# A change to a kernel

A Trainium2 kernel in raw Bass. Each change is traced through the code before it is run; then its result is given, and at the end why.

## The inputs

From the reference program:

~~~python
D_MODEL = 1024
BATCH = 1
SEQ = 512
DEPTH = 2
N_MIXERS = 2
PLE_DIM = 256
CONV_DIM = D_MODEL
CONV_WIDTH = 31
HEAD_DIM = 64
HEADS_PER_GROUP = 8
DILATION_GROUPS = ((128, 1), (512, 4), (2048, 16))
N_GROUPS = len(DILATION_GROUPS)
QKV_DIM = N_GROUPS * HEADS_PER_GROUP * HEAD_DIM
ATTN_OUT_DIM = HEADS_PER_GROUP * HEAD_DIM
BLOCK = 128
ROPE_THETA = 500000.0
ROT_DIM = HEAD_DIM // 4
EPS = 1e-6
NEG_INF = -1e30
N_CONV_LAYERS = (DEPTH + 1) // 2
N_ATTN_LAYERS = DEPTH // 2
OUT_SCALE = (2.0 * DEPTH) ** -0.5
PLE_SCALE = 0.5
DEPTH_2 = 1
CHUNK = 64
ATT_HEADS = 8
ATT_KV_HEADS = 2
ATT_HEAD_DIM = 64
IDX_HEADS = 8
IDX_HEAD_DIM = 64
TOPK_MAX = 256
Q_BLOCK = 128
MLSTM_HEADS = 4
MLSTM_QK_DIM = 64
MLSTM_V_DIM = 128
CONV_WIDTH_2 = 4
MIX_A = ATT_HEADS * ATT_HEAD_DIM
MIX_B = MLSTM_HEADS * MLSTM_V_DIM
D_FF = 2816
D_IN = sum(SPLIT_WIDTHS)
_drawn_inputs = setup_inputs
def setup_inputs(seed=0):
    out = dict(first_inputs(seed))
    for name, value in second_inputs(seed + 1).items():
        if name != "x":
            out[name + "_2"] = value
    return out
def setup_inputs(seed=0):
    import zlib
    import numpy as np
    out = dict(_drawn_inputs(seed))
    spreads = {}
    factors = {'norm_g': 7.191,
     'conv_dw_b': 5.406,
     'conv_ln_g': 8.0,
     'conv_ln_b': 8.0,
     'attn_q_norm': 8.0,
     'attn_k_norm': 8.0,
     'ple_norm_g': 33.731,
     'ffn1_norm_2': 5.276,
     'mix_norm_2': 3.849,
     'q_norm_2': 94.389,
     'k_norm_2': 92.637,
     'idx_k_norm_2': 112.232,
     'conv_b_2': 28.871,
     'b_i_2': 200.0,
     'b_f_2': 39.472,
     'm_head_norm_2': 64.0,
     'ffn2_norm_2': 23.702}
    for name, (base, spread) in spreads.items():
        noise = np.random.default_rng([zlib.crc32(name.encode()), seed]).standard_normal(out[name].shape)
        drawn = base * np.exp(spread * noise) if base else spread * noise
        out[name] = __import__('jax').numpy.asarray(drawn.astype(out[name].dtype))
    for name, factor in factors.items():
        out[name] = (out[name] * factor).astype(out[name].dtype)
    return out
~~~

## The kernel

This version passes the check below. Parts that the changes do not touch are left out, as marked.

~~~python
from collections import defaultdict
from contextlib import ExitStack, contextmanager
import numpy as np
import concourse.bass as bass
from concourse import mybir
P = 128
S = 512
D = 1024
KC = D // P
RING = 4
AHEAD = 2
EPS = 1e-6
NEG = -1e30
TAKEN = -3e38
CONV_W = 31
D_FF = 2816
FF = D_FF // P
HEAD = 64
GROUPS = 3
TOPK = 128
MH = 4
NQ = S // P
# ... lines 23 to 34 left out
    PARAMS[_name] = _at
    _at += _n
# ... lines 37 to 45 stand in the diff
BARRIERS = (4,)
# ... lines 47 to 53 stand in the diff
PAD = 32
class Counts:
    def __init__(self):
        self.n, self.rate, self.i = defaultdict(int), {}, None
    def at(self, sem, off=0):
        v = self.n.get(sem, 0) + off
        if self.i is not None and self.rate.get(sem, 0):
            if v <= 0 and not isinstance(sem, str):
                raise ValueError(f"a wait in a loop against {v}: {sem.name}")
            return self.i * self.rate[sem] + v
        return v
    def up(self, sem, by=1):
        self.n[sem] = self.n.get(sem, 0) + by
        return self.at(sem)
    @contextmanager
    def repeat(self, eng, times, rates):
        before = dict(self.n)
# ... lines 71 to 82 left out
SUM_SLOT = {t + 1: n for n, t in enumerate(QK_TILES)}
ROT_SLOT = {t + 2: n for n, t in enumerate(QK_TILES)}
# ... lines 85 to 96 stand in the diff
    with ctx:
        def sb(name, shape, dt=F32):
            return ctx.enter_context(nc.sbuf_tensor(name, shape, dt))
        def sem(name):
            return ctx.enter_context(nc.semaphore(name))
        X = sb("X", [P, KC, S])
        H_hi = sb("H_hi", [P, KC, S], F32R)
        H_lo = sb("H_lo", [P, KC, S], F32R)
# ... lines 105 to 109 left out
        sq = sb("sq", [P, 2, S])
        tmp = sb("tmp", [P, 2, S])
# ... lines 112 to 115 left out
        ps = ctx.enter_context(nc.psum_tensor("ps", [P, 8, S], F32))
# ... lines 117 to 123 left out
        def scope(*specs):
            with ExitStack() as s:
                return [s.enter_context(nc.sbuf_tensor(n, sh, dt)) for n, sh, dt in specs]
        with ExitStack() as s_first:
# ... lines 128 to 137 left out
            _, _, _, rp = scope(("rp_Y", [P, KC, S], F32), ("rp_G", [P, KC, S], F32), ("rp_raw", [P, 4, S], F32),
# ... lines 139 to 146 left out
        m_hi, m_lo = scope(("m_hi", [P, KC, S], F32R), ("m_lo", [P, KC, S], F32R))
        with ExitStack() as s_mix:
            def keep(n, sh, dt):
                return s_mix.enter_context(nc.sbuf_tensor(n, sh, dt))
            yb_hi, yb_lo = keep("yb_hi", [P, 4, S], F32R), keep("yb_lo", [P, 4, S], F32R)
# ... lines 152 to 154 left out
            ds_P, ds_PT = keep("ds_P", [P, 2, S], F32), keep("ds_PT", [P, 2, S], F32)
            ds_st, ds_mx = keep("ds_st", [P, 32, 4], F32), keep("ds_mx", [P, 8], F32)
            ds_U = X
            with ExitStack() as s_ml:
                ml_U, ml_k, ml_m, ml_h, ml_EB, ml_cT = [s_ml.enter_context(nc.sbuf_tensor(n, sh, F32)) for n, sh in (
                    ("ml_U", [P, 12, S]), ("ml_k", [HEAD, MH, S]), ("ml_m", [4, 2, S]), ("ml_h", [P, S]),
                    ("ml_EB", [P, S]), ("ml_cT", [P, NQ, 4]))]
                ml_sm, ml_g = scope(("ml_sm", [P, S], F32), ("ml_g", [4, 4, S], F32))
# ... lines 163 to 170 stand in the diff
            "par_loaded", "late_loaded", "con_loaded", "ple_loaded", "mask_loaded", "pos_loaded"))
        stored, spilled, restored, x_kept, x_back = (sem(n) for n in (
            "stored", "spilled", "restored", "x_kept", "x_back"))
        hi_done = sem("hi_done")
        lo_done = sem("lo_done")
        tile_done = sem("tile_done")
        read_out = sem("read_out")
# ... lines 178 to 180 left out
        gated = sem("gated")
# ... lines 182 to 195 left out
        tmp_done = sem("tmp_done")
        split_hi = sem("split_hi")
        split_lo = sem("split_lo")
# ... lines 199 to 234 left out
        followed = {}
# ... lines 236 to 239 left out
                if v and s not in (tile_done, read_out, "prep", "tile") and s not in landed:
# ... lines 241 to 252 left out
            return ds_U[:, m - 2, :], "q_norm2"
        def mix_out(s_):
# ... lines 255 to 261 stand in the diff
            if t < IDX_TILE:
                return ml_U[:, t - 1, :]
# ... lines 264 to 266 left out
        def allowed(b):
            at = (0, 0, 2 * P, 5 * P)[b]
            return ds_acc[:, at:at + P * (b + 1)]
# ... lines 270 to 273 left out
        def attention_over(k, chunk=(), unit=()):
            for kind, sems in (("chunk", chunk), ("unit", unit)):
# ... lines 276 to 284 left out
        def _(sp):
# ... lines 286 to 295 left out
            for n in range(n_tiles // RING * RING, n_tiles + AHEAD):
                sp.wait_ge(lo_done, n - RING + 1)
                sp.dma_start(w_raw[:, n % RING, :], weights[n % N_TILES]).then_inc(landed[n % RING], 16)
            for m in range(KC):
                sp.wait_ge(read_out, READ0[LAST] + m + 1)
                sp.dma_start(out[:, m:m + 1, :], X[:, m:m + 1, :]).then_inc(stored, 16)
            sp.wait_ge(stored, 16 * KC)
        @block.gpsimd
        def _(pool):
# ... lines 305 to 320 left out
        def _(act):
            k = Counts()
            k.up(x_summed)
            def link(instr):
                instr.then_inc(act_chain, 1)
                act.wait_ge(act_chain, k.up(act_chain))
            def copy(out_ap, in_ap):
                return act.activation(out_ap, in_ap, ACT.Copy)
            def prep():
                n = k.n.get("prep", 0)
                s = n % RING
                act.wait_ge(landed[s], k.up(landed[s], 16))
                if n >= RING:
                    act.wait_ge(tile_done, k.at("prep", 1 - RING))
                copy(w_hi[:, s, :], w_raw[:, s, :]).then_inc(hi_done, 1)
                k.up("prep")
            def prep_rates(tiles, **more):
                return {"prep": tiles, **{landed[s]: 4 * tiles for s in range(RING)}}
# ... lines 339 to 374 left out
            def split(dst, src_slot=None, src=None):
                act.wait_ge(tmp_done, k.up(tmp_done))
                copy(dst, tmp[:, src_slot, :] if src is None else src).then_inc(split_hi, 1)
                k.up(split_hi)
# ... lines 379 to 519 left out
            for c in range(5):
                a = c - 1
                for j in range(SLOTS):
# ... lines 523 to 547 left out
                    if c < 4:
# ... lines 549 to 557 left out
                        else:
                            act.wait_ge(tile_done, k.at(tile_done))
                            raw = at_raw[:, 6 * (c % 2) + QK_TILES.index(j), :]
                            copy(raw, ps[:, 0, :]).then_inc(read_out, 1)
# ... lines 562 to 567 left out
            act.dma_start(pl_P1[:, :, :], spill).then_inc(restored, 16)
# ... lines 569 to 584 left out
            for t in range(13):
# ... lines 586 to 597 left out
                if 0 <= t - 4 < MH:
# ... lines 599 to 601 left out
                    copy(ml_k[:, h, :], ps[0:HEAD, 7, :]).then_inc(qk_copied, 1)
# ... lines 603 to 605 left out
                if t == 10:
                    act.wait_ge(small_turned, 2)
                    copy(ml_cT[:, :, :], ps[:, 4, 0:16].rearrange("p (b h) -> p b h", h=4)).then_inc(small_copied, 1)
                if t == 12:
                    act.wait_ge(v_turned, V0 + 1)
                    copy(ml_U[:, 4, :], ps[:, 5, :]).then_inc(v_copied, 1)
# ... lines 612 to 614 left out
                act.wait_ge(tile_done, k.up(tile_done))
                copy(first_out(t), ps[:, bank_of(k.n["prep"] - AHEAD - 1), :]).then_inc(read_out, 1)
# ... lines 617 to 630 left out
            for s_ in range(15):
                h, phase = divmod(s_, 3)
# ... lines 633 to 639 stand in the diff
                    act.wait_ge(max_made, h + 1)
                    copy(ml_NM[:, :], ps[:, 5, :])
                    act.activation(ml_EB[:, :], ps[:, 4, :], ACT.Exp).then_inc(max_copied, 1)
                    act.wait_ge(max_copied, h + 1)
                    act.wait_ge(diag_done, h + 1)
                    for b in range(NQ):
# ... lines 646 to 648 left out
                        if b < NQ - 1:
                            last = act.activation(ml_E[:, at.start + P:at.stop], ml_NM[:, P * (b + 1):S], ACT.Exp,
                                                  bias=ml_cT[:, b, h:h + 1])
                        last.then_inc(decay_done, 1)
                if s_ - 1 in HEAD_SUMS:
                    kind, _ = HEAD_SUMS[s_ - 1]
# ... lines 655 to 661 stand in the diff
                    prep()
                    act.wait_ge(tile_done, k.up(tile_done))
                    gate = MIX_TILES[s_][0] == "o"
                    act.activation(mix_out(s_), ps[:, (s_ + 1) % 2, :], ACT.Sigmoid if gate else ACT.Copy)\
                        .then_inc(read_out, 1)
                    k.up(read_out)
                    if gate:
                        logs()
                if HEAD_SUMS.get(s_ + 1, "h")[0] == "c":
                    act.wait_ge(read_out, k.at(read_out))
                    square(dsa_chunk(HEAD_SUMS[s_ + 1][1])[0])
# ... lines 673 to 693 stand in the diff
                if u >= 2:
# ... lines 695 to 723 stand in the diff
            stage_end(act, "act", k, 12)
            begin(k, 13)
# ... lines 726 to 731 left out
        def _(dve):
            k = Counts()
            k.up(x_summed)
            def link(instr):
                instr.then_inc(dve_chain, 1)
                dve.wait_ge(dve_chain, k.up(dve_chain))
            def prep():
                n = k.n.get("prep", 0)
                s = n % RING
                dve.wait_ge(hi_done, k.up(hi_done))
                dve.tensor_tensor(w_lo[:, s, :], w_raw[:, s, :], w_hi[:, s, :].bitcast(F32), ALU.subtract)\
                    .then_inc(lo_done, 1)
                k.up("prep")
            def prep_rates(tiles):
                return {"prep": tiles, hi_done: tiles}
# ... lines 747 to 751 left out
            def refine(to):
                link(dve.tensor_tensor(to[:, :], r0[:, :], r0[:, :], ALU.mult))
                link(dve.scalar_tensor_tensor(to[:, :], to[:, :], -0.5, var[:, :], ALU.mult, ALU.mult))
                dve.scalar_tensor_tensor(to[:, :], to[:, :], 1.5, r0[:, :], ALU.add, ALU.mult).then_inc(rs_done, 1)
# ... lines 756 to 773 left out
            def split_x(m, n, hi, lo, gain):
                sum_x(n)
                if hi is not None:
                    for j in range(m, m + n):
                        dve.wait_ge(split_hi, k.up(split_hi))
                        dve.scalar_tensor_tensor(lo[:, j, :], X[:, j, :], col(gain, j), hi[:, j, :].bitcast(F32),
                                                 ALU.mult, ALU.subtract).then_inc(split_lo, 1)
# ... lines 781 to 785 left out
            def split(dst, src, hi):
                dve.wait_ge(split_hi, k.up(split_hi))
                dve.tensor_tensor(dst, src, hi.bitcast(F32), ALU.subtract).then_inc(split_lo, 1)
                k.up(split_lo)
            def normed(gain):
                for c in range(KC + 1):
                    if c < KC:
                        if c >= 2:
                            dve.wait_ge(split_lo, k.at(split_lo))
# ... lines 795 to 808 left out
                    dve.tensor_tensor(tmp[:, v, :], ps[:, bank_of(k.n["prep"] - AHEAD - 1), :], rx[:, :], ALU.mult)\
# ... lines 810 to 839 left out
                        dve.tensor_tensor(sq[:, j, :], ps[:, bank_of(k.n["prep"] - AHEAD - 1), :], rx[:, :],
                                          ALU.mult).then_inc(scaled, 1)
# ... lines 842 to 844 left out
                        dve.tensor_tensor(tmp[:, j, :], ps[:, bank_of(k.n["prep"] - AHEAD - 1), :], rx[:, :],
                                          ALU.mult).then_inc(read_out, 1)
# ... lines 847 to 955 left out
            def gate(a):
                dve.wait_ge(o_done, UNITS * (a + 1))
                dve.wait_ge(gated, silus + a + 1)
                dve.tensor_tensor(tmp[:, 0, :].rearrange("p (l r) -> p r l", r=4),
                                  ps[:, 6, :].rearrange("p (r l) -> p r l", r=4),
                                  at_SG[:, a % 2, :].rearrange("p (l r) -> p r l", r=4), ALU.mult)\
                    .then_inc(tmp_done, 1)
                k.up(tmp_done)
                split(at_Yl[:, a, :], tmp[:, 0, :], at_Yh[:, a, :])
            silus = k.n[gated]
            k.up(gated, 4)
            for c in range(5):
                a = c - 1
                for j in range(SLOTS):
# ... lines 970 to 987 left out
                    if c < 4:
# ... lines 989 to 994 left out
                        if j == 9 or j % 3 == 2:
                            dve.wait_ge(tile_done, k.at(tile_done))
# ... lines 997 to 1013 left out
            for m in range(4):
# ... lines 1015 to 1017 left out
                dve.wait_ge(tile_done, k.up(tile_done))
# ... lines 1019 to 1024 left out
            ple(pl_P1, H_hi, H_lo, "ffn1")
# ... lines 1026 to 1029 left out
            begin(k, 8)
            adds_to_x(3, 0.5, None, None, None)
            stage_end(dve, "dve", k, 8)
# ... lines 1033 to 1047 stand in the diff
                    dve.wait_ge(act_out, k.up(act_out))
                    if h == 0:
                        instr = dve.tensor_scalar(acc, ds_P[:, 0, 0:P * (b + 1)], IW[:, b, 0:1], None, ALU.mult)
                    else:
                        instr = dve.scalar_tensor_tensor(acc, ds_P[:, h % 2, 0:P * (b + 1)], IW[:, b, h:h + 1], acc,
                                                         ALU.mult, ALU.add)
# ... lines 1054 to 1056 left out
            for t in range(13):
                prep()
                dve.wait_ge(read_out, k.up(read_out))
                if t == 0:
# ... lines 1061 to 1064 left out
                    dve.tensor_scalar(ml_g[:, 1, :], ml_g[:, 1, :], par[0:4, PARAMS["b_f"]:PARAMS["b_f"] + 1],
                                      None, ALU.add).then_inc(gates_in, 1)
# ... lines 1067 to 1079 left out
                if t == 4:
# ... lines 1081 to 1088 left out
                    dve.tensor_tensor(ml_m[:, 1, :], ml_m[:, 0, :], g[:, 2, :], ALU.subtract).then_inc(gates_done, 1)
# ... lines 1090 to 1096 left out
                if t - 13 in TOP_ROUNDS:
                    top_rounds(t - 13)
            k.up(pe_out, 24)
            for s_ in range(15):
# ... lines 1101 to 1109 stand in the diff
                if phase == 1 and h < MH:
                    dve.wait_ge(max_copied, h + 1)
                    for b in range(NQ):
                        instr = dve.tensor_tensor(ml_NMd[:, b, :], ml_NM[:, b * P:(b + 1) * P],
                                                  const("diag_causal"), ALU.add)
                    instr.then_inc(diag_done, 1)
                if phase == 2 and h < MH:
                    dve.wait_ge(kq_made, h + 1)
                    for b in range(NQ):
                        dve.wait_ge(decay_done, NQ * h + b + 1)
# ... lines 1120 to 1125 left out
                if s_ - 1 in HEAD_SUMS:
                    kind, m = HEAD_SUMS[s_ - 1]
# ... lines 1128 to 1133 left out
                    else:
                        link(dve.scalar_tensor_tensor(tmp[:, 0, :], ml_h[:, :], col("m_head", m), rs[:, :],
                                                      ALU.mult, ALU.mult))
                        dve.tensor_tensor(tmp[:, 1, :], tmp[:, 0, :], ml_U[:, 8 + m, :], ALU.mult)\
                            .then_inc(tmp_done, 1)
                        dve.wait_ge(tmp_done, k.up(tmp_done))
                if phase == 2 and h:
                    split(yb_lo[:, h - 1, :], tmp[:, 1, :], yb_hi[:, h - 1, :])
                if s_ in TOP_ROUNDS:
# ... lines 1143 to 1155 stand in the diff
                if u >= 2:
                    dve.wait_ge(t_done, k.up(t_done))
                dve.wait_ge(s_done, k.up(s_done))
                bias = const("diag_block") if b == 0 else allowed(b)
                link(dve.tensor_tensor_reduce(out=ds_P[:, u % 2, 0:n], in0=ps[:, 4 + u % 2, 0:n], in1=bias,
                                              scale=HEAD ** -0.5, scalar=TAKEN, op0=ALU.add, op1=ALU.max,
                                              accum_out=ds_st[:, u, 0:1]))
                dve.tensor_scalar(ds_st[:, u, 1:2], ds_st[:, u, 0:1], -1.0, None, ALU.mult).then_inc(m_done, 1)
# ... lines 1164 to 1171 stand in the diff
                if u < 31:
                    masked(u + 1)
                n = P * (units[u][2] + 1)
                dve.wait_ge(e_done, k.up(e_done))
                link(dve.reciprocal(ds_st[:, u, 3:4], ds_st[:, u, 2:3]))
# ... lines 1177 to 1186 stand in the diff
            k.up(t_done, 2)
            k.up(o_done, 32)
# ... lines 1189 to 1208 stand in the diff
            ffn_up()
            stage_end(dve, "dve", k, 13)
# ... lines 1211 to 1214 left out
        def _(pe):
            k = Counts()
            k.up(x_summed)
            def tile(groups, arriving=None, room=None):
                s = k.n.get("tile", 0) % RING
                k.up("tile")
                pe.wait_ge(lo_done, k.up(lo_done))
                for bank, first, last, blocks in groups:
                    if room is not None and bank in room:
                        pe.wait_ge(read_out, room[bank])
                    for n, (b, x_hi, x_lo) in enumerate(blocks):
                        if arriving is not None:
                            pe.wait_ge(split_lo, arriving[n])
                        wh = w_hi[:, s, b * P:(b + 1) * P]
                        wl = w_lo[:, s, b * P:(b + 1) * P]
                        for q, (w, x) in enumerate(((wh, x_hi), (wh, x_lo), (wl, x_hi))):
                            mm = pe.matmul(ps[:, bank, :], w, x, start=first and n == 0 and q == 0,
                                           stop=last and n == len(blocks) - 1 and q == 2)
                mm.then_inc(tile_done, 1)
            def arrivals(per=1):
                return [k.n[split_lo] - KC // per + 1 + n // per for n in range(KC)]
            def blocks(hi, lo, n=KC, at=0, first=0):
                return [(first + b, hi[:, at + b, :], lo[:, at + b, :]) for b in range(n)]
# ... lines 1238 to 1267 left out
            def down(first, last_pair):
                for m in range(KC):
                    pe.wait_ge(read_out, max(first if m // 2 % 2 == last_pair // 2 else first - 1, k.at(read_out, -3)))
# ... lines 1271 to 1274 left out
            def up():
                for u in range(2):
                    pe.wait_ge(read_out, k.at(read_out, -1))
                    tile([(bank_of(k.n["tile"]), True, True, blocks(H_hi, H_lo))], None if u else arrivals())
                    if u == 0:
                        norm()
                    tile([(bank_of(k.n["tile"]), True, True, blocks(H_hi, H_lo))])
                    k.up(read_out)
                with k.repeat(pe, FF // 2 - 1, {"tile": 4, lo_done: 4, read_out: 2}):
                    for u in range(2):
                        pair(H_hi, H_lo)
                k.up(split_lo, FF)
            begin(k, 0)
            pe.wait_ge(con_loaded, 16)
            for q in range(4):
                pe.wait_ge(sq_done, k.up(sq_done))
                for j in range(2):
                    mm = pe.matmul(ps[:, 7, :], ones, (sq, tmp)[q % 2][:, j, :], start=q + j == 0, stop=q + j == 4)
# ... lines 1293 to 1358 left out
            for c in range(5):
                a = c - 1
                for j in range(SLOTS):
# ... lines 1362 to 1400 left out
                    if a >= 0 and j < UNITS:
                        rows, r = slice(HEAD * (j // 4), HEAD * (j // 4) + HEAD), j % 4
# ... lines 1403 to 1408 left out
                        for g in (1, 2):
                            mm = pe.matmul(ps[:, 3, (g - 1) * P:g * P], at_raw[rows, q + 2 * g, r:S:4],
                                           at_raw[rows, q + 2 * g + 1, r:S:4], start=True, stop=True)
                        mm.then_inc(s_done, 1)
                    if c < 4 and j in V_SLOT:
                        g = V_SLOT[j]
                        pe.wait_ge(rs_done, sums + len(QK_TILES) * c + 2 * g + 2)
                        for b in range(NQ):
                            v = at_vT[:, b * P:(b + 1) * P] if g == 0 else at_vT[:, b:S:4]
                            mm = pe.transpose(ps[:, 1, b * P:(b + 1) * P], v, ident)
# ... lines 1419 to 1447 left out
            def turn_values(h, bank):
# ... lines 1449 to 1451 left out
                for b in range(NQ):
                    mm = pe.transpose(ps[:, bank, b * P:(b + 1) * P], ml_U[:, 4 + h, b * P:(b + 1) * P], ident)
# ... lines 1454 to 1456 left out
            for t in range(13):
                single(H_hi, H_lo, None if t else arrivals(), READ0[9] - 3 + bank_of(k.n["tile"]) if t < 4 else 0)
                if t == 1:
                    pe.wait_ge(read_out, k.at(read_out, -1))
                    for b in range(NQ):
                        mm = pe.transpose(ps[:, 4, b * P:(b + 1) * P], ml_sm[:, b * P:(b + 1) * P], ident)
                    mm.then_inc(small_turned, 1)
# ... lines 1464 to 1478 left out
                if t == 9:
                    pe.wait_ge(rs_done, k.at(rs_done))
                    pe.wait_ge(gates_done, 1)
                    for b in range(NQ):
                        mm = pe.transpose(ps[:, 4, 4 * b:4 * b + 4], ml_g[:, 0, b * P:(b + 1) * P], ident[0:4, 0:4])
                    mm.then_inc(small_turned, 1)
                if t >= 11:
                    turn_values(t - 11, 5)
                if t >= 10:
# ... lines 1488 to 1492 left out
                    for h in range(8):
                        if h >= 2 or b > 1:
                            pe.wait_ge(act_out, k.up(act_out))
                        rows = slice(HEAD * (h % 2), HEAD * (h % 2) + HEAD)
                        pe.matmul(ps[:, 6 + h % 2, 0:P * (b + 1)], ds_U[rows, 4 + h // 2, b * P:(b + 1) * P],
                                  ds_kvi[rows, 1, 0:P * (b + 1)], start=True, stop=True).then_inc(pe_out, 1)
# ... lines 1499 to 1501 left out
            for s_ in range(15):
                h, phase = divmod(s_, 3)
# ... lines 1504 to 1509 left out
                if phase == 0 and h < MH:
# ... lines 1511 to 1513 left out
                    else:
                        pe.wait_ge(kq_done, NQ * h)
                    for n in range(2):
                        mm = pe.matmul(ps[:, 5 - n, :],
                                       con[0:4, h:h + 1].to_broadcast([4, P]),
                                       ml_m[:, n, :], start=True, stop=True)
                    mm.then_inc(max_made, 1)
                if phase == 1 and h < MH:
                    pe.wait_ge(max_copied, h + 1)
                    pe.wait_ge(qk_copied, MH)
                    for b in range(NQ):
                        mm = pe.matmul(flat(ps[:, 4:7, :])[:, key_block(b)], ml_k[:, h, b * P:(b + 1) * P],
                                       ml_U[0:HEAD, h, b * P:S], start=True, stop=True)
                    mm.then_inc(kq_made, 1)
                if phase == 2 and h < MH:
                    if h:
                        pe.wait_ge(h_done, h)
                    for b in range(NQ):
                        pe.wait_ge(kq_done, NQ * h + b + 1)
                        for bank, w in ((2, ml_U[:, 4 + h, b * P:(b + 1) * P]), (3, ones)):
# ... lines 1534 to 1540 stand in the diff
                        mm = pe.transpose(ps[:, 7, b * P:(b + 1) * P], ds_kvi[:, 2, b * P:(b + 1) * P], ident)
                    mm.then_inc(v_turned, 1)
                if s_ in HEAD_SUMS:
# ... lines 1544 to 1550 stand in the diff
                    k.up(r0_done)
            k.up(split_lo, MH)
# ... lines 1553 to 1569 stand in the diff
                rows = slice(HEAD * half, HEAD * half + HEAD)
                if u >= 2:
                    pe.wait_ge(m_done, k.up(m_done))
                pe.matmul(ps[:, 4 + u % 2, 0:P * (b + 1)], ds_U[rows, c, b * P:(b + 1) * P],
                          ds_kvi[rows, 0, 0:P * (b + 1)], start=True, stop=True).then_inc(s_done, 1)
# ... lines 1575 to 1579 left out
            for u in range(33):
                if u < 32:
                    b = units[u][2]
                    pe.wait_ge(p_done, k.up(p_done))
                    for kb in range(b + 1):
                        mm = pe.transpose(ps[:, 6 + u % 2, kb * P:(kb + 1) * P],
                                          ds_P[:, u % 2, kb * P:(kb + 1) * P], ident)
                    mm.then_inc(t_done, 1)
# ... lines 1588 to 1603 stand in the diff
                    k.up(o_done)
            k.up(m_done, 2)
            k.up(split_lo, 4)
# ... lines 1607 to 1615 stand in the diff
                k.up(read_out)
            k.up(split_lo, 4)
            stage_end(pe, "pe", k, 11)
            begin(k, 12)
            for u in range(KC):
                single(m_hi, m_lo, None if u else arrivals(2), READ0[12] - 1 if u < 4 else 0)
            squared()
            k.up(split_lo, KC)
# ... lines 1624 to 1630 left out
def _tiles(w):
    k, m = w.shape
    return w.reshape(k // P, P, m // P, P).transpose(2, 1, 0, 3)
def _cols(v):
    return np.asarray(v).reshape(-1, P).T
def kernel(x, p, positions, norm_g, conv_w_in, conv_dw, conv_dw_b, conv_ln_g, conv_ln_b, conv_w_out, attn_w_in,
# ... lines 1637 to 1651 left out
    spill = nc.dram_tensor("spill", (P, KC, S), F32, kind="Internal").ap()
# ... lines 1653 to 1655 left out
def _arrays(x, p, positions, norm_g, conv_w_in, conv_dw, conv_dw_b, conv_ln_g, conv_ln_b, conv_w_out, attn_w_in,
# ... lines 1657 to 1662 left out
    at = [0]
    def put(tiles):
        n, width = len(tiles), tiles.reshape(len(tiles), P, -1).shape[2]
        weights[at[0]:at[0] + n, :, :width] = tiles.reshape(n, P, width)
        at[0] += n
    def paired(a, b):
        return np.stack([_tiles(a), _tiles(b)], axis=1).reshape(-1, P, a.shape[0])
    def wide(w):
        t = _tiles(w)
        per = KC // t.shape[2]
        return t.reshape(-1, per, P, t.shape[2], P).transpose(0, 2, 1, 3, 4)
# ... lines 1674 to 1694 left out
    put(np.stack([t[n] for c in range(4) for n in [s + 4 * g + c for g in range(3) for s in (0, 12, 24)] + [36 + c]]))
    put(wide(attn_w_out[0]))
    put(_tiles(ple_w_gate[1]))
    ffn(ffn1_w_gate_2, ffn1_w_up_2, ffn1_w_down_2)
    w = w_in_2[0]
    q, kk, v, iq, ik, iw, mx, mv, mi, mf, mo, ga, gb = np.split(
        w, np.cumsum([512, 128, 128, 512, 64, 8, 512, 512, 4, 4, 512, D]), axis=1)
    small = np.zeros((D, P), f)
# ... lines 1703 to 1718 stand in the diff
    params = np.zeros((P, NPARAM), f)
    def param(name, v):
# ... lines 1721 to 1772 left out
~~~

## The check

Each version is built for the chip and then run in the instruction-level simulator with its race detector on. The run must end, and the outputs must be finite and agree with the reference within bounds. A version can fail by a data race, a semaphore race, a deadlock, NaN or inf, wrong values, a read of memory that it has not written, or a refusal by the build. The simulator fills memory that was never written with NaN and refuses most reads of bytes that still belong to an earlier tile.

## Change 1, to the kernel above

~~~diff
--- before.py
+++ after.py
@@ -37,9 +37,9 @@
 NPARAM = _at
 CONSTS = {"ident": 0, "ones": 128, "head_ones": 256, "rot": 384, "diag_block": 512, "diag_causal": 640}
 NCONST = 768
-N_TILES = 34 + 4 + 8 + 8 + 40 + 4 + 8 + (2 * FF + 24) + 40 + 8 + 8 + (2 * FF + 24)
-READS = (8, 8, 8, 8, 40, 4, 8, FF, 8, 24, 4, 4, 8, FF, 8)
-TILES = (34, 4, 8, 8, 40, 4, 8, 2 * FF, 24, 24, 12, 12, 8, 2 * FF, 24)
+N_TILES = 32 + 4 + 8 + 8 + 40 + 4 + 8 + (2 * FF + 24) + 40 + 8 + 8 + (2 * FF + 24)
+READS = (8, 8, 8, 8, 40, 4, 8, FF, 8, 28, 16, 4, 8, FF, 8)
+TILES = (32, 4, 8, 8, 40, 4, 8, 2 * FF, 24, 28, 16, 4, 8, 2 * FF, 24)
 TILES0 = [sum(TILES[:n]) for n in range(15)]
 READ0 = [4 + sum(READS[:n]) for n in range(15)]
 LAST = 14
@@ -47,7 +47,7 @@
 PI = 3.1415925
 ROUND = 1.5 * 2.0 ** 23
 TURN = (6.28125, 0.0019350051879882812, 3.019916e-07)
-DIAG = (1, 1, 1, 2, 1, 1, 1, 2)
+DIAG = (1,) * KC
 PE_TAPS = [tuple(range(2, 2 * 8 + 1, 2)) if n == 1 else tuple(range(2, 31, 2)) + (29,) for n in DIAG]
 DVE_TAPS = [tuple(t for t in range(CONV_W) if t not in taps) for taps in PE_TAPS]
 CONV0 = [sum(3 + n for n in DIAG[:c]) for c in range(KC + 1)]
@@ -85,12 +85,15 @@
 V_SLOT = {3 * g + 3: g for g in range(GROUPS)}
 UNITS = 8
 IDX_TILE = 5
-HEAD_SUMS = {2: ("c", 0), 3: ("h", 0), 5: ("c", 2), 6: ("h", 1), 7: ("c", 3), 8: ("c", 4), 9: ("h", 2),
-             10: ("c", 5), 12: ("h", 3)}
-MIX_TILES = (("v", 3), ("kv", 0), ("kv", 2), ("o", 0), ("q", 0), ("q", 1), ("o", 1), ("q", 2), ("q", 3), ("o", 2),
-             ("o", 3))
-TOP_ROUNDS = {**{s: 1 for s in (-2, -1, 0, 1)}, **{s: 2 for s in (2, 3, 4, 5)}, **{s: 3 for s in (6, 7, 8, 9)}}
-GATE_AT = {8 * m + u: (m, n) for m in range(4) for n, u in enumerate((1, 3, 6))}
+HEAD_SUMS = {2: ("c", 0), 3: ("c", 2), 4: ("h", 0), 5: ("c", 3), 6: ("c", 4), 7: ("h", 1), 8: ("c", 5),
+             10: ("h", 2), 13: ("h", 3)}
+MIX_TILES = (("v", 3), ("kv", 0), ("q", 0), ("o", 0), ("q", 1), ("q", 2), ("o", 1), ("q", 3), ("kv", 2), ("o", 2),
+             ("o", 3), ("ga", 0), ("ga", 1), ("ga", 2), ("ga", 3))
+TOP_ROUNDS = {**{s: 1 for s in range(-2, 6)}, **{s: 2 for s in range(6, 14)}}
+FILL = {**{u: ("gb", u) for u in range(8)}, **{8 + 2 * n: ("ga", 4 + n) for n in range(4)},
+        17: ("pb", 0), 20: ("pb", 1), 24: ("pb", 2), 28: ("pb", 3)}
+FILL_NO = {u: n for n, u in enumerate(FILL)}
+SIGMOIDS_AT = 9
 TIMES = {"chunk": 4 * len(QK_TILES), "unit": 4 * UNITS}
 def build(nc, weights, x_in, ple_in, pos_in, params_in, consts_in, masks_in, out, spill):
     ctx = ExitStack()
@@ -163,8 +166,7 @@
                 ml_NM, ml_NMd, ml_E = scope(("ml_NM", [P, S], F32), ("ml_NMd", [P, NQ, P], F32),
                                             ("ml_E", [P, 10 * P], F32))
             ya_hi, ya_lo = keep("ya_hi", [P, 4, S], F32R), keep("ya_lo", [P, 4, S], F32R)
-            mb = keep("mb", [P, KC, S], F32)
-            mg_s, mg_t = scope(("mg_s", [P, 2, S], F32), ("mg_t", [P, 2, S], F32))
+            mb, ga_late = keep("mb", [P, KC, S], F32), keep("ga_late", [P, 4, S], F32)
         landed = [sem(f"landed{i}") for i in range(RING)]
         x_loaded = [sem(f"x_loaded{q}") for q in range(4)]
         par_loaded, late_loaded, con_loaded, ple_loaded, mask_loaded, pos_loaded = (sem(n) for n in (
@@ -255,7 +257,12 @@
             kind, n = MIX_TILES[s_]
             if kind in ("v", "o"):
                 return ml_U[:, (4 if kind == "v" else 8) + n, :]
+            if kind == "ga":
+                return gate_a(n)
             return ds_U[:, n, :] if kind == "q" else ds_kvi[:, n, :]
+        def gate_a(n, width=None):
+            t, n = (X, 4 + n) if n < 4 else (ga_late, n - 4)
+            return t[:, n, :] if width is None else t[:, n:n + width, :]
         def first_out(t):
             if t == 0:
                 return ml_sm[:, :]
@@ -633,7 +640,7 @@
                 if s_ < 3:
                     act.wait_ge(v_turned, V0 + s_ + 2)
                     copy(ml_U[:, 5 + s_, :], ps[:, 5 if s_ == 0 else 7, :]).then_inc(v_copied, 1)
-                if phase == 0 and h:
+                if phase == 1 and h:
                     act.wait_ge(h_done, h)
                     square(ml_h[:, :])
                 if phase == 1 and h < MH:
@@ -655,7 +662,7 @@
                     guess(7, 1.0 / (P if kind == "h" else HEAD), sq_used)
                 if phase == 2 and h:
                     split(yb_hi[:, h - 1, :], 1)
-                if s_ == 5:
+                if s_ == 10:
                     act.wait_ge(v_turned, V0 + MH + 1)
                     copy(ds_kvi[:, 2, :], ps[:, 7, :]).then_inc(v_copied, 1)
                 if s_ < len(MIX_TILES):
@@ -673,21 +680,32 @@
             k.up(n_done, 6)
             stage_end(act, "act", k, 9)
             begin(k, 10)
-            units = [(c, half, b) for c in range(4) for half in range(2) for b in range(NQ)]
+            units = [(c, half, b) for b in range(NQ) for c in range(4) for half in range(2)]
             def exps(u):
                 n = P * (units[u][2] + 1)
                 act.wait_ge(m_done, k.up(m_done))
                 act.activation(ds_P[:, u % 2, 0:n], ds_P[:, u % 2, 0:n], ACT.Exp, bias=ds_st[:, u, 1:2],
                                accum_out=ds_st[:, u, 2:3]).then_inc(e_done, 1)
                 k.up(e_done)
+            def out_hi(b):
+                copy(ya_hi[:, :, b * P:(b + 1) * P], ps[:, 2 + b % 2, :].rearrange("p (c q) -> p c q", q=P))\
+                    .then_inc(split_hi, 1)
+                k.up(split_hi)
             exps(0)
             for u in range(32):
                 if u < 31:
                     exps(u + 1)
-                if u - 1 in GATE_AT and GATE_AT[u - 1][1] == 1:
+                if u - 1 in FILL and FILL[u - 1][0] != "pb":
+                    kind, n = FILL[u - 1]
                     act.wait_ge(tile_done, k.at(tile_done))
-                    act.activation(sq[:, 0:2, :], ps[:, 0:2, :], ACT.Sigmoid).then_inc(gated, 1)
-                    k.up(gated)
+                    copy(mb[:, n, :] if kind == "gb" else gate_a(n), ps[:, FILL_NO[u - 1] % 2, :]).then_inc(read_out, 1)
+                    k.up(read_out)
+                if u == SIGMOIDS_AT:
+                    act.wait_ge(read_out, k.at(read_out))
+                    for m in range(4):
+                        act.activation(mb[:, 2 * m:2 * m + 2, :], mb[:, 2 * m:2 * m + 2, :], ACT.Sigmoid)\
+                            .then_inc(gated, 1)
+                        k.up(gated)
                     logs()
                 n = P * (units[u][2] + 1)
                 act.wait_ge(t_done, k.up(t_done))
@@ -695,29 +713,29 @@
                     act.wait_ge(o_done, k.up(o_done))
                 copy(ds_PT[:, u % 2, 0:n], ps[:, 6 + u % 2, 0:n]).then_inc(pt_done, 1)
                 k.up(pt_done)
-                if u in GATE_AT:
+                if u in FILL:
                     prep()
                     k.up(tile_done)
                 if u % 8 == 0 and u:
                     act.wait_ge(o_done, k.at(o_done, 1))
-                    copy(ya_hi[:, u // 8 - 1, :], ps[:, 2 + (u // 8 - 1) % 2, :]).then_inc(split_hi, 1)
-                    k.up(split_hi)
+                    out_hi(u // 8 - 1)
             k.up(o_done, 2)
             act.wait_ge(o_done, k.at(o_done))
-            copy(ya_hi[:, 3, :], ps[:, 3, :]).then_inc(split_hi, 1)
-            k.up(split_hi)
-            act.dma_start(X[:, :, :], spill).then_inc(x_back, 16)
+            out_hi(3)
+            act.dma_start(X[:, 0:4, :], spill[:, 0:4, :]).then_inc(x_back, 16)
+            k.up(read_out, 4)
             stage_end(act, "act", k, 10)
             begin(k, 11)
             for m in range(4):
-                for _ in range(3):
-                    prep()
-                act.wait_ge(tile_done, k.up(tile_done, 3))
-                act.activation(mg_s[:, :, :], ps[:, 4 * (m % 2):4 * (m % 2) + 2, :], ACT.Sigmoid).then_inc(gated, 1)
+                act.activation(gate_a(2 * m, 2), gate_a(2 * m, 2), ACT.Sigmoid).then_inc(gated, 1)
                 k.up(gated)
+            for m in range(4):
+                prep()
                 act.wait_ge(tmp_done, k.up(tmp_done))
-                copy(m_hi[:, 2 * m:2 * m + 2, :], mg_t[:, :, :]).then_inc(split_hi, 1)
+                copy(m_hi[:, 2 * m:2 * m + 2, :], mb[:, 2 * m:2 * m + 2, :]).then_inc(split_hi, 1)
                 k.up(split_hi)
+                if m == 1:
+                    act.dma_start(X[:, 4:8, :], spill[:, 4:8, :]).then_inc(x_back, 16)
             stage_end(act, "act", k, 11)
             begin(k, 12)
             adds_to_x(1, H_hi, "ffn2")
@@ -1033,15 +1051,19 @@
             begin(k, 9)
             newton(4, 1.0 / D, rx)
             normed("mix")
+            def top_eight(acc):
+                link(dve.max(ds_mx[:, :], acc))
+                link(dve.match_replace(acc, ds_mx[:, :], acc, TAKEN))
+            def to_bias(acc):
+                link(dve.tensor_scalar(acc, acc, TAKEN, -NEG, ALU.is_equal, ALU.mult))
+                link(dve.tensor_scalar(acc, acc, NEG, None, ALU.add))
             def top_rounds(s_):
                 b = TOP_ROUNDS[s_]
                 acc = allowed(b)
-                for _ in range(4):
-                    link(dve.max(ds_mx[:, :], acc))
-                    link(dve.match_replace(acc, ds_mx[:, :], acc, TAKEN))
+                for _ in range(2):
+                    top_eight(acc)
                 if TOP_ROUNDS.get(s_ + 1) != b:
-                    link(dve.tensor_scalar(acc, acc, TAKEN, -NEG, ALU.is_equal, ALU.mult))
-                    link(dve.tensor_scalar(acc, acc, NEG, None, ALU.add))
+                    to_bias(acc)
             def index_scores(b):
                 acc = allowed(b)
                 for h in range(8):
@@ -1101,9 +1123,8 @@
                 h, phase = divmod(s_, 3)
                 if phase == 0 and h:
                     dve.wait_ge(sums_made, h)
-                    link(dve.tensor_scalar(tmp[:, 0, :], ps[:, 3, :], -1.0, None, ALU.mult))
+                    link(dve.scalar_tensor_tensor(tmp[:, 0, :], ps[:, 3, :], -1.0, ml_EB[:, :], ALU.mult, ALU.max))
                     link(dve.tensor_tensor(tmp[:, 0, :], ps[:, 3, :], tmp[:, 0, :], ALU.max))
-                    link(dve.tensor_tensor(tmp[:, 0, :], tmp[:, 0, :], ml_EB[:, :], ALU.max))
                     link(dve.reciprocal(tmp[:, 0, :], tmp[:, 0, :]))
                     dve.tensor_tensor(ml_h[:, :], ps[:, 2, :], tmp[:, 0, :], ALU.mult).then_inc(h_done, 1)
                     dve.wait_ge(h_done, h)
@@ -1143,13 +1164,16 @@
                     top_rounds(s_)
             stage_end(dve, "dve", k, 9)
             begin(k, 10)
-            units = [(c, half, b) for c in range(4) for half in range(2) for b in range(NQ)]
-            def gate(m):
-                dve.wait_ge(tile_done, TILES0[10] + 3 * (m + 1))
-                dve.wait_ge(gated, k.up(gated))
-                dve.tensor_tensor(mb[:, 2 * m:2 * m + 2, :], sq[:, 0:2, :], ps[:, 0:2, :], ALU.mult)\
+            units = [(c, half, b) for b in range(NQ) for c in range(4) for half in range(2)]
+            def gate(u):
+                m = FILL[u][1]
+                dve.wait_ge(tile_done, TILES0[10] + FILL_NO[u] + 1)
+                dve.wait_ge(gated, sigmoids + m + 1)
+                dve.tensor_tensor(mb[:, 2 * m:2 * m + 2, :], mb[:, 2 * m:2 * m + 2, :], ps[:, 0:2, :], ALU.mult)\
                     .then_inc(read_out, 1)
-                k.up(read_out)
+            sigmoids = k.n[gated]
+            k.up(gated, 4)
+            k.up(read_out, len(FILL))
             def masked(u):
                 b = units[u][2]
                 n = P * (b + 1)
@@ -1164,8 +1188,9 @@
                 k.up(m_done)
             def out_lo(c):
                 dve.wait_ge(split_hi, k.up(split_hi))
-                dve.tensor_tensor(ya_lo[:, c, :], ps[:, 2 + c % 2, :], ya_hi[:, c, :].bitcast(F32), ALU.subtract)\
-                    .then_inc(split_lo, 1)
+                q = slice(c * P, (c + 1) * P)
+                dve.tensor_tensor(ya_lo[:, :, q], ps[:, 2 + c % 2, :].rearrange("p (c q) -> p c q", q=P),
+                                  ya_hi[:, :, q].bitcast(F32), ALU.subtract).then_inc(split_lo, 1)
                 k.up(split_lo)
             masked(0)
             for u in range(32):
@@ -1177,10 +1202,14 @@
                 dve.tensor_scalar(ds_P[:, u % 2, 0:n], ds_P[:, u % 2, 0:n], ds_st[:, u, 3:4], None, ALU.mult)\
                     .then_inc(p_done, 1)
                 k.up(p_done)
-                if u in GATE_AT:
+                if u in FILL:
                     prep()
-                if u - 1 in GATE_AT and GATE_AT[u - 1][1] == 2:
-                    gate(GATE_AT[u - 1][0])
+                if u - 1 in FILL and FILL[u - 1][0] == "pb":
+                    gate(u - 1)
+                if u < TOPK // 8:
+                    top_eight(allowed(3))
+                    if u == TOPK // 8 - 1:
+                        to_bias(allowed(3))
                 if u % 8 == 0 and u:
                     out_lo(u // 8 - 1)
             out_lo(3)
@@ -1189,20 +1218,19 @@
             stage_end(dve, "dve", k, 10)
             begin(k, 11)
             for m in range(4):
-                for _ in range(3):
-                    prep()
+                prep()
                 dve.wait_ge(gated, k.up(gated))
-                dve.tensor_tensor(mg_t[:, :, :], mg_s[:, :, :], ps[:, 4 * (m % 2) + 2:4 * (m % 2) + 4, :], ALU.mult)\
-                    .then_inc(read_out, 1)
+                dve.wait_ge(tile_done, k.up(tile_done))
+                g, y = gate_a(2 * m, 2), mb[:, 2 * m:2 * m + 2, :]
+                dve.tensor_tensor(g, g, ps[:, 4 * (m % 2) + 2:4 * (m % 2) + 4, :], ALU.mult).then_inc(read_out, 1)
                 dve.wait_ge(read_out, k.up(read_out))
-                dve.tensor_tensor(mg_t[:, :, :], mg_t[:, :, :], mb[:, 2 * m:2 * m + 2, :], ALU.add)\
-                    .then_inc(tmp_done, 1)
+                dve.tensor_tensor(y, y, g, ALU.add).then_inc(tmp_done, 1)
                 dve.wait_ge(tmp_done, k.up(tmp_done))
-                split(m_lo[:, 2 * m:2 * m + 2, :], mg_t[:, :, :], m_hi[:, 2 * m:2 * m + 2, :])
+                split(m_lo[:, 2 * m:2 * m + 2, :], y, m_hi[:, 2 * m:2 * m + 2, :])
                 dve.wait_ge(split_lo, k.at(split_lo))
             stage_end(dve, "dve", k, 11)
             begin(k, 12)
-            dve.wait_ge(x_back, 16)
+            dve.wait_ge(x_back, 32)
             adds_to_x(1, 1.0, H_hi, H_lo, "ffn2")
             stage_end(dve, "dve", k, 12)
             begin(k, 13)
@@ -1534,7 +1562,7 @@
                             mm = pe.matmul(ps[:, bank, P * b:S], w, ml_E[:, key_block(b)], start=b == 0,
                                            stop=b == NQ - 1, skip_group_check=True)
                     mm.then_inc(sums_made, 1)
-                if s_ == 4:
+                if s_ == 9:
                     pe.wait_ge(rs_done, k.at(rs_done))
                     pe.wait_ge(read_out, k.at(read_out, -1))
                     for b in range(NQ):
@@ -1544,7 +1572,7 @@
                     pe.wait_ge(rs_done, k.at(rs_done))
                     if s_ == 2:
                         pe.wait_ge(v_copied, V0 + MH)
-                    if s_ == 5:
+                    if s_ == 10:
                         pe.wait_ge(v_copied, V0 + MH + 1)
                     sum_squares(0, 1, 7, None if HEAD_SUMS[s_][0] == "h" else head_ones)
                     k.up(rs_done)
@@ -1553,17 +1581,17 @@
             k.up(n_done, 5)
             stage_end(pe, "pe", k, 9)
             begin(k, 10)
-            def branch(m, n):
-                if n == 0:
+            def fill(u):
+                kind, n = FILL[u]
+                if kind == "pb":
                     pe.wait_ge(read_out, k.at(read_out))
-                if n < 2:
-                    tile([(n, True, True, blocks(H_hi, H_lo))])
+                    pe.wait_ge(split_lo, values)
+                    tile([(i, True, True, blocks(yb_hi, yb_lo, n=4, first=4 * i)) for i in range(2)])
                 else:
-                    pe.wait_ge(gated, followed[9, gated] + m + 1)
-                    pe.wait_ge(split_lo, k.at(split_lo))
-                    tile([(i, True, True, blocks(yb_hi, yb_lo, n=4, first=4 * i)) for i in range(2)])
-                    k.up(read_out)
-            units = [(c, half, b) for c in range(4) for half in range(2) for b in range(NQ)]
+                    pe.wait_ge(read_out, k.at(read_out, -1))
+                    tile([(FILL_NO[u] % 2, True, True, blocks(H_hi, H_lo))])
+                k.up(read_out)
+            units = [(c, half, b) for b in range(NQ) for c in range(4) for half in range(2)]
             values = k.n[split_lo]
             def scores(u):
                 c, half, b = units[u]
@@ -1588,16 +1616,16 @@
                     k.up(t_done)
                 if u < 30:
                     scores(u + 2)
-                if u in GATE_AT:
-                    branch(*GATE_AT[u])
+                if u in FILL:
+                    fill(u)
                 if u:
                     c, half, b = units[u - 1]
                     rows = slice(HEAD * half, HEAD * half + HEAD)
                     pe.wait_ge(pt_done, k.up(pt_done))
-                    if u % 8 == 1 and c >= 2:
-                        pe.wait_ge(split_lo, values + c - 1)
+                    if u % 8 == 1 and b >= 2:
+                        pe.wait_ge(split_lo, values + b - 1)
                     for kb in range(b + 1):
-                        mm = pe.matmul(ps[rows, 2 + c % 2, b * P:(b + 1) * P],
+                        mm = pe.matmul(ps[rows, 2 + b % 2, c * P:(c + 1) * P],
                                        ds_kvi[:, 2, kb * P + rows.start:kb * P + rows.stop],
                                        ds_PT[:, (u - 1) % 2, kb * P:(kb + 1) * P], start=kb == 0, stop=kb == b)
                     mm.then_inc(o_done, 1)
@@ -1607,9 +1635,7 @@
             stage_end(pe, "pe", k, 10)
             begin(k, 11)
             for m in range(4):
-                pe.wait_ge(read_out, k.at(read_out, -1 if m else 0))
-                for n in range(2):
-                    tile([(4 * (m % 2) + n, True, True, blocks(H_hi, H_lo))])
+                pe.wait_ge(read_out, k.at(read_out, -1))
                 if m == 0:
                     pe.wait_ge(split_lo, k.at(split_lo))
                 tile([(4 * (m % 2) + 2 + n, True, True, blocks(ya_hi, ya_lo, n=4, first=4 * n)) for n in range(2)])
@@ -1703,16 +1729,15 @@
     small[:, 0:8], small[:, 32:36], small[:, 64:68] = iw, mi, mf
     heads = [64 * h + d for c in range(4) for h in (c, c + 4) for d in range(64)]
     parts = {"v": _tiles(mv), "o": _tiles(mo), "q": _tiles(q[:, heads]),
-             "kv": np.concatenate([_tiles(kk), _tiles(kk), _tiles(v)])}
+             "kv": np.concatenate([_tiles(kk), _tiles(kk), _tiles(v)]), "ga": _tiles(ga), "gb": _tiles(gb),
+             "pb": wide(w_proj_b_2[0])}
     for part in (small, mx, np.concatenate([ik, ik], axis=1), iq, mv[:, 0:3 * P]):
         put(_tiles(part))
     for kind, n in MIX_TILES:
         put(parts[kind][n:n + 1])
-    for gate, proj in ((gb, w_proj_b_2[0]), (ga, w_proj_a_2[0][heads])):
-        g, pr = _tiles(gate), wide(proj)
-        for m in range(4):
-            put(g[2 * m:2 * m + 2])
-            put(pr[m:m + 1])
+    for kind, n in FILL.values():
+        put(parts[kind][n:n + 1])
+    put(wide(w_proj_a_2[0][heads]))
     put(_tiles(w_out_2[0]))
     ffn(ffn2_w_gate_2, ffn2_w_up_2, ffn2_w_down_2)
     assert at[0] == N_TILES
~~~

### Trace

1. The diff in order.
   - Constants: `N_TILES`, `READS`, `TILES` are recounted, and `DIAG` becomes all ones.
   - Tables: `HEAD_SUMS`, `MIX_TILES` (11 to 15 entries), `TOP_ROUNDS`, and new `FILL`, `FILL_NO`, `SIGMOIDS_AT`.
   - SBUF: `mg_s`, `mg_t` are replaced by `ga_late`; `gate_a` maps ga 0..3 to `X[:, 4:8]`.
   - ACT stage 9: the `ml_h` square moves to phase 1, the value copy to `s_ == 10`.
   - ACT stage 10: unit order by `b`, `out_hi`, fill copies, in-place sigmoids, half of the X restore. Stage 11: gate sigmoids, one `prep` per m, the other half.
   - DVE: top-k split, fused denominator, `gate(u)`, `out_lo`, stage 11 merge, `x_back` 32.
   - PE: transpose at `s_ == 9`, `fill`, output columns by `c`, stage 11 with one tile per m.
   - Host: weight order.

2. Counts. `TILES` sums to 32+4+8+8+40+4+8+44+24+28+16+4+8+44+24 = 296. `N_TILES` is 104+68+40+8+8+68 = 296. Stage 9 has 13+15 = 28 tiles and reads. `FILL` has 8+4+4 = 16, against 16 in both lists. Stage 11 has 4 and 4. The conv stage has 8·(3+1) = 32. `PE_TAPS` for n = 1 is 2..16 step 2, eight diagonals, one 1024-wide tile; `DVE_TAPS` takes the other 23. The definition of `bank_of` and the callers of `down` are left out. Tile starts shift by 2, which preserves pair parity; nothing printed breaks.

3. Weight order. The host puts `MIX_TILES` entries, then `FILL.values()`, whose insertion order is ascending u (0..7, 8,10,12,14, 17,20,24,28), then four `wide` tiles. PE consumes them in that order. `wide` for pb gives two output chunks of four blocks per tile, matching `first=4 * i`.

4. Space. `mg_s` and `mg_t` were 4 KiB each per partition; `ga_late` is 4·512·4 = 8 KiB. The total is unchanged.

5. Sums of squares in stage 9. Does each source exist when squared? kv0 is written at 1 and c0 squared at 1; q0 at 2, c2 at 2; q1 at 4, c3 at 4; q2 at 5, c4 at 5; q3 at 7, c5 at 7, each behind `act.wait_ge(read_out, ...)`. Head squares run at s_ = 4, 7, 10, 13 behind `h_done`, for sums at the same steps. Heads are finished at 5, 8, 11, 14, where `phase == 2 and h` splits h-1 after the product. The output gates land at 3, 6, 9, 10, before each use.

6. Does moving the square release `ml_EB` too early? `act.wait_ge(h_done, h)` still stands before the phase 1 `Exp` into `ml_EB`, since the square block precedes it. The fused op is max(-s, EB), then max with s: the same value, with one PSUM input per instruction.

7. Value transpose. kv2 is tile 8. At s_ = 9 the wait is `k.at(read_out, -1)`. PE's tile lines here are left out; with the tile's count taken at the head of the step, the wait asks for steps 0..8. ACT copies bank 7 at s_ = 10, and the h2 sum into bank 7 waits for `V0 + MH + 1`. ACT squares h2 before that copy and neither waits on PE's sum, so no cycle.

8. `X[:, 4:8]` held the index queries. PE reads them for t = 10..12 only, 24 matmuls. ACT writes ga at s_ = 11..14 after `tile_done` of those later tiles; the Trainium skill's TensorE page states that matmuls complete in program order, so the reads are over.

9. Top-k. Blocks 1 and 2 get 8 steps times 2 rounds = 16 rounds = 128 entries. Block 3 gets u = 0..15 and `to_bias` at 15. Its first use is `masked(24)`, issued at u = 23. Blocks 1 and 2 finish at s_ = 5 and 13, before units 8 and 16.

10. Fill banks. u = 0 writes bank 0 with all but stage 9's last read complete; that last tile (s_ = 14) was in bank 1. u = 1 requires all stage 9 reads; u = 2 requires fill 0's read. ACT at u = 1 waits for fill 0 and copies bank 0 while PE may write bank 1. pb at 17 writes both banks after 12 reads. Later pb tiles wait for DVE's preceding read. ACT posts the first 12 `read_out` increments and DVE the last four, separated by PE's wait, so no wait can be met by the wrong source.

11. Sigmoids at u = 9: gb 7 (u = 7) was copied at ACT u = 8. At u = 9 ga 4 is copied first, then `read_out` is waited for to base+9, which covers every gb copy. `gate` for pb 0 at DVE u = 18 waits for `sigmoids + 1` and tile 13. The first `mb` write comes after ACT's split waited on DVE's last `ml_U` use, so the memory shared with the `ml_` buffers is free.

12. Output. Bank 2 takes b = 0 and 2, bank 3 takes b = 1 and 3. At u = 8 ACT waits for eight `o_done`, and PE then writes bank 3. At unit 16 PE waits for `values + 1`, at unit 24 for `values + 2`: `out_lo(0)` and `out_lo(1)`. The view "p (c q)" puts column block c into `ya[:, c, bP:]`. Could ACT at u = 8 hang? PE's PV of unit 7 needs `p_done(8)`, issued before DVE's `out_lo`, and fill 8, whose wait asks only for fills 0..6 read. No cycle.

13. Does ACT's stage 11 sigmoid read `ga_late` 5..7 before its own copies land? ACT has no direct `read_out` wait after u = 9. PE's pb 0 waits for all 12 reads, then posts later `o_done`, and ACT waits for the last `o_done`. The chain closes it.

14. X restore. Chunks 0..3 are reloaded after all `o_done`, so every score matmul is over. Chunks 4..7 are reloaded at m = 1 after the second `tmp_done`, posted by DVE's add that last reads `X[:, 6:8]`. Both DMAs share `x_back`, but the only printed wait is for the full 32.

15. Stage 11. m = 0 writes banks 2,3 after all `split_lo`; m = 2 reuses them after base+1 reads. DVE waits `gated`, one `tile_done` and `read_out` before adding into `mb`, which also orders stage 10's product. Stage 12's `READ0[12] - 1` covers m = 2 in banks 2,3.

16. Forecast. No fault survives. The riskiest new access is `X[:, 4:8]` holding gates until the second restore; `act.wait_ge(tmp_done, k.up(tmp_done))` before that DMA closes it. The residual doubt is the left-out bank and stage bookkeeping under shifted tile numbers. The version should pass.

Verdict before the run: it passes the check (chance of passing: 83 in 100).

### Result

The version deadlocked.

~~~text
DeadlockException: Deadlock detected!
simulate(): machine quiescent with 13 timeline(s) still parked — deadlock:
  Core 0: ACT waits for DVE, DVE waits for ACT.
  The program has branches, so an instruction said to be still to come may never run.
  Core 0: ACT is stuck at I-1779 (Activation, kernel.py:335): tmp_done (Sem144) is 58 and must be >= 59. DVE I-4691 (TensorTensor, kernel.py:1158) would add 1, but comes 6 instructions after I-4679, where DVE is stuck; 9 more instructions would add to it.
  Core 0: DVE is stuck at I-4679 (TensorTensor, kernel.py:760): hi_done (Sem119) is 192 and must be >= 193. ACT I-1782 (Activation, kernel.py:335) would add 1, but comes 2 instructions aft
~~~

## Trying a fix

ACT waits in `split(yb_hi[:, h - 1, :], 1)` for `tmp_done` 59; DVE's head product would post it. DVE waits in `prep()` for `hi_done` 193; the message is cut inside that line. `TILES0[9]` is 172, and with `AHEAD` 2 the count 193 belongs to the prep of s_ = 5. There ACT's split stands before its `prep()`, while DVE reaches its prep before the product. Formerly `3: ("h", 0)` put the product at 4; the new `4: ("h", 0)` puts it at 5. The entries 7, 10 and 13 repeat this at 8, 11 and 14, where all 15 `MIX_TILES` now need a prep. ACT must prepare first. Moving its split behind the tile copy cures all four, keeps the new sum schedule, and also suits a likely `read_out` wait of DVE.

~~~diff
--- before.py
+++ after.py
@@ -661,6 +661,4 @@
                     kind, _ = HEAD_SUMS[s_ - 1]
                     guess(7, 1.0 / (P if kind == "h" else HEAD), sq_used)
-                if phase == 2 and h:
-                    split(yb_hi[:, h - 1, :], 1)
                 if s_ == 10:
                     act.wait_ge(v_turned, V0 + MH + 1)
@@ -675,4 +673,6 @@
                     if gate:
                         logs()
+                if phase == 2 and h:
+                    split(yb_hi[:, h - 1, :], 1)
                 if HEAD_SUMS.get(s_ + 1, "h")[0] == "c":
                     act.wait_ge(read_out, k.at(read_out))
~~~

ACT now posts `hi_done` and `read_out` of the step before it waits for the product, so DVE can pass its prep and reach it. The current PE tile was prepared two steps earlier and does not need this product. No count changes, and the split still precedes the chunk's square. The remaining risk is a second fault that the deadlock hid, in the left-out waits or in the unit loop of stage 10, which has not run yet. Chance of passing: 76 in 100.

The patched version passed the check.

The run confirms that the patched version completes all stages in the simulator, stage 10 included; it settles nothing about a chip. The patch cures the cycle without undoing the new sum schedule. "ACT must prepare first" is too strong: an earlier product would also serve. "all 15 `MIX_TILES` now need a prep" is, of the four steps, new only for 11 and 14, since the former 11 tiles already gave steps 0 to 10 a prep. The "likely `read_out` wait" guesses at left-out lines.

## Why change 1 failed

Two engines hang if each waits for an increment that the other posts only after its own wait; one of the two has to post before it waits. The rule comes from the waits in the code. Formerly the product was made in the step before ACT's split, so it did not need the prep of the split's own step. A chip would hang too (not run): the Trainium skill's page on debugging hangs lists unsatisfiable semaphore waits as a cause.

The trace in hindsight. Step 5 went wrong. It says "Heads are finished at 5, 8, 11, 14, where `phase == 2 and h` splits h-1 after the product". That holds for DVE's own program order, but the place of ACT's split relative to ACT's `prep()` was never compared.

The printed ACT order is split, the `s_ == 10` copy, then `prep()`. On DVE, after the product come only its wait, the split and `top_rounds`, so its prep can stand only in the left-out lines before the product. The printed body of that prep waits for `hi_done`. These lines were enough to suspect the cycle before the run.

Steps 7 and 12 did test for cycles, but for other waits. The counts in steps 2, 9, 10 and 11 hold on recount, except that step 2's "Tile starts shift by 2" misses stage 11, whose start moves from 210 to 216; the parity holds there too. Step 16's "No fault survives" falls with step 5; its forecast of a pass holds only for the patched version.

To carry over. When a table change moves a producer into the same loop step as its consumer on another engine, write out both engines' order within that step, prep handshakes included, and look for a wait placed before the increment the producer needs.
